# A change to a kernel

A Trainium2 kernel in Tile for eight cores. Each change is traced through the code before it is run; then its result is given, and at the end why.

## The inputs

From the reference program:

~~~python
D_MODEL = 1024
BATCH = 1
SEQ = 512
DEPTH = 1
EPS = 1e-6
NEG_BIG = -1e30
LB_FLOOR = 1e-20
A_HEADS = 4
A_HEAD_DIM = 64
A_KV_LATENT = 128
IDX_HEADS = 4
IDX_DIM = 64
MAX_TOPK = 256
Q_BLOCK = 128
N_BUCKETS = 32
MAX_DISTANCE = 128
B_HEADS = 4
B_DK = 64
B_DV = 64
B_GATE_RANK = 16
B_GATE_TAU = 16.0
C_WIDTH = 256
C_BLOCKS = 4
C_CONV = 4
C_EXP = 8.0
D_HEADS = 4
D_DK = 64
D_DV = 64
CHUNK = 64
N_BRANCH = 4
D_FF = 4 * D_MODEL
IN_SPLITS = (
    A_HEADS * A_HEAD_DIM, A_KV_LATENT, IDX_HEADS * IDX_DIM, IDX_DIM, IDX_HEADS,
    B_HEADS * B_DK, B_HEADS * B_DK, B_HEADS * B_DV, B_GATE_RANK, B_HEADS * B_DV,
    C_WIDTH, C_WIDTH,
    D_HEADS * D_DK, D_HEADS * D_DK, D_HEADS * D_DV, D_HEADS * D_DV,
)
IN_COLS = sum(IN_SPLITS)
kernel_name = 'hybrid_dsa_gla_rglru_hgrn2_block'
_first_inputs = setup_float32
~~~

The reference program's inputs, by name, type and shape, before any split over the cores:

~~~text
x: bfloat16 [1, 512, 1024]
norm1_g: bfloat16 [1, 1024]
w_in: bfloat16 [1, 1024, 3284]
w_gate: bfloat16 [1, 1024, 4096]
b_gate: bfloat16 [1, 4096]
kv_norm_g: bfloat16 [1, 128]
w_uk: bfloat16 [1, 4, 64, 128]
w_uv: bfloat16 [1, 4, 128, 64]
rel_bias: bfloat16 [32, 4]
w_gk2: bfloat16 [1, 16, 256]
b_gk: bfloat16 [1, 256]
gla_norm_g: bfloat16 [1, 64]
conv_w: bfloat16 [1, 4, 256]
conv_b: bfloat16 [1, 256]
w_rg_a: bfloat16 [1, 4, 64, 64]
b_rg_a: bfloat16 [1, 256]
w_rg_x: bfloat16 [1, 4, 64, 64]
b_rg_x: bfloat16 [1, 256]
lru_lambda: bfloat16 [1, 256]
lb_param: bfloat16 [1, 256]
hgrn_norm_g: bfloat16 [1, 64]
w_br_a: bfloat16 [1, 256, 1024]
w_br_b: bfloat16 [1, 256, 1024]
w_br_c: bfloat16 [1, 256, 1024]
w_br_d: bfloat16 [1, 256, 1024]
w_out: bfloat16 [1, 1024, 1024]
norm2_g: bfloat16 [1, 1024]
w_ff1: bfloat16 [1, 1024, 4096]
w_ff2: bfloat16 [1, 4096, 1024]
final_norm_g: bfloat16 [1024]
~~~

## The kernel

This version passes the check below.

~~~python
import math
from contextlib import ExitStack
import ml_dtypes
import numpy as np
import concourse.bass as bass
from concourse import mybir
ACT = mybir.ActivationFunctionType
ALU = mybir.AluOpType
AX = mybir.AxisListType.X
BF = mybir.dt.bfloat16
F32 = mybir.dt.float32
RG = [list(range(8))]
EIGHT = ("core_a", "core_b", "hbm")
NEG = -1e30
EPS = 1e-6
SMALL = [16, 4, 1, 8, 2]
SLOTS = [(256, 0, 0), (128, 0, 1), (64, 1, 0), (32, 1, 1), (16, 2, 0), (8, 2, 1), (4, 3, 0), (2, 3, 1), (1, 4, 0)]
def input_shard_spec():
    return {
        "norm2_g": (None, EIGHT),
        "w_br_a": (None, None, EIGHT),
        "w_br_b": (None, None, EIGHT),
        "w_br_c": (None, None, EIGHT),
        "w_br_d": (None, None, EIGHT),
        "w_out": (None, None, EIGHT),
        "w_ff1": (None, None, EIGHT),
        "w_ff2": (None, EIGHT, None),
    }
def _bucket_onehot():
    n = np.maximum(np.arange(8)[:, None] * 64 + 63 - np.arange(576)[None, :], 0)
    nf = np.maximum(n, 16).astype(np.float32)
    large = 16 + (np.log(nf / np.float32(16)) / np.float32(math.log(8.0)) * np.float32(16)).astype(np.int32)
    b = np.where(n < 16, n, np.minimum(large, 31))
    return (np.arange(32)[None, :, None] == b[:, None, :]).astype(ml_dtypes.bfloat16)
def _tables():
    q = np.arange(8)[:, None, None] * 64 + (63 - np.arange(128) % 64)[None, :, None]
    s = np.arange(512)[None, None, :]
    full = np.where(s <= q, s * -1e-20, NEG).astype(np.float32)
    top = np.concatenate([full[:, :64, :256], full[:, 64:, 256:]], axis=1)
    sel = np.zeros((8, 128, 8), np.float32)
    for c in range(8):
        b = float(c < 4)
        d = 1.0 - b
        sel[c] = [b, d, NEG if b else math.log(1e-20), 1 / 16 if b else 1.0, 0.125 * b + 0.5 * d, 0.5 * d, 0, 0]
    t = np.arange(128)[None, :]
    u = np.arange(128)[:, None]
    mats = [(u > t), (u <= t), np.ones((128, 128), bool)]
    for m in (64, 32, 16, 8, 4, 2, 1):
        same = (u // (2 * m)) == (t // (2 * m))
        ref = (t // (2 * m)) * 2 * m + m - 1
        mats.append(same & (((t <= ref) & (u > t) & (u <= ref)) | ((t > ref) & (u > ref) & (u <= t))))
    mats = np.stack(mats, axis=1).astype(ml_dtypes.bfloat16)
    j = np.arange(128)[:, None] % 32
    i = np.arange(32)[None, :]
    masks = [(j // (2 * m) == i // (2 * m)) & (j % (2 * m) < m) & (i % (2 * m) >= m) for m in SMALL]
    masks.append(j == i)
    masks = np.stack(masks, axis=1).astype(ml_dtypes.bfloat16)
    eye = np.eye(128, dtype=np.float32)
    stack = np.concatenate([np.eye(64), np.eye(64)], axis=0)
    stack = np.concatenate([stack, stack], axis=1).astype(np.float32)
    swap = np.roll(eye, 64, axis=1)
    k = np.arange(128)
    fold = (k[:, None] % 32 == k[None, :] % 32).astype(np.float32)
    consts = np.concatenate([stack, swap, fold], axis=1)
    half = [(k[:, None] // 64 == g) & (k[:, None] % 64 == k[None, :] % 64) for g in range(2)]
    rows = [(k[None, :] // 32 == c) & (k[:64, None] == 32 * h + k[None, :] % 32) for h in range(2) for c in range(4)]
    rows = np.concatenate(rows, axis=1).astype(ml_dtypes.bfloat16)
    eyes = np.concatenate([eye, 2 * eye] + half, axis=1).astype(ml_dtypes.bfloat16)
    cb = np.concatenate([mats.reshape(128, -1), masks.reshape(128, -1)], axis=1)
    return top, sel, cb, consts, eyes, rows
def kernel(tc, ins, outs):
    nc = tc.nc
    pid = nc.partition_id()
    with tc.sbuf_pool(name="sb", bufs=1) as sb, ExitStack() as st:
        _build(tc, nc, pid, ins, outs, sb, st)
def _build(tc, nc, pid, ins, outs, sb, st):
    pools = [sb]
    def T(shape, dt, name, main=False):
        return (sb if main else pools[-1]).tile(shape, dt, name=name)
    def push(name):
        stk = ExitStack()
        pools.append(stk.enter_context(tc.sbuf_pool(name=name, bufs=1, reuse_waits="tile")))
        return stk
    banks = ExitStack()
    psum = {n: banks.enter_context(tc.psum_pool(name="ps" + n, bufs=b)) for n, b in (("a", 3), ("g", 3), ("c", 1), ("h", 1))}
    def PS(shape=(128, 512), dt=F32, pool="a"):
        return psum[pool].tile(list(shape), dt, name="ps" + pool)
    def after(*ins_):
        stk = ExitStack()
        for i in ins_:
            stk.enter_context(tc.issue_after(i.ins))
        return stk
    V, S, G, TE = nc.vector, nc.scalar, nc.gpsimd, nc.tensor
    top_np, sel_np, cb_np, consts_np, eyes_np, rows_np = _tables()
    top_d = nc.inline_tensor(top_np, name="c_top")
    sel_d = nc.inline_tensor(sel_np, name="c_sel")
    cb_d = nc.inline_tensor(cb_np, name="c_cb")
    consts_d = nc.inline_tensor(consts_np, name="c_consts")
    rows_d = nc.inline_tensor(rows_np, name="c_rows")
    eyes_d = nc.inline_tensor(eyes_np, name="c_eyes")
    hot_d = nc.inline_tensor(_bucket_onehot(), name="c_hot")
    isd = pid // 4
    par = pid % 2
    tq = pid // 2
    h4 = pid % 4
    x = ins["x"][0]
    w_in = ins["w_in"][0]
    LN = "natural_log_exp_and_others"
    S.preload_act_table_set(LN)
    YC = T([128, 4, 2, 128], BF, "YC", True)
    YF = T([128, 8, 512], BF, "YF", True)
    YL = YF[0:64]
    YA = T([128, 2, 8, 64], BF, "YA", True)
    M = T([128, 8, 512], BF, "M", True)
    XG = T([128, 8, 512], BF, "XG", True)
    X1 = T([64, 8, 128], BF, "X1", True)
    quad = lambda t, h: t[:, 4 * h : 4 * h + 4, :].rearrange("p a (b f) -> p (a b) f", b=2)
    REC = [quad(M, 0), quad(M, 1)]
    FIN = [quad(YF, 0), quad(YF, 1)]
    early = push("early")
    pre = push("pre")
    xt = T([128, 4, 1024], BF, "xt")
    xs = T([128, 4, 1024], BF, "xs")
    for t in range(4):
        nc.sync.dma_start(out=xt[:, t, :], in_=x[128 * t : 128 * t + 128, :])
    pools.append(pools[1])
    eyes = T([128, 512], BF, "eyes", True)
    eye = eyes[:, 0:128]
    nc.gpsimd.dma_start(out=eyes[:], in_=eyes_d[:])
    rows = T([32, 128], BF, "rows")
    V.memset(rows[:], 0.0)
    n1 = T([8, 128], BF, "n1")
    nc.gpsimd.dma_start(out=n1[:], in_=ins["norm1_g"][0].rearrange("(k p) -> k p", p=128))
    sel = T([128, 8], F32, "sel", True)
    nc.gpsimd.dma_start(out=sel[:], in_=sel_d[bass.ds(pid, 1)].rearrange("a p f -> (a p) f"))
    hot = T([32, 576], BF, "hot")
    nc.gpsimd.dma_start(out=hot[:], in_=hot_d[bass.ds(pid, 1)].rearrange("a p f -> (a p) f"))
    relb = T([32, 4], BF, "relb")
    nc.gpsimd.dma_start(out=relb[:], in_=ins["rel_bias"][:, :])
    wgk2 = T([16, 64], BF, "wgk2")
    bgk = T([1, 64], BF, "bgk")
    nc.gpsimd.dma_start(out=wgk2[:], in_=ins["w_gk2"][0][:, bass.ds(h4 * 64, 64)])
    nc.gpsimd.dma_start(out=bgk[:], in_=ins["b_gk"][:, bass.ds(h4 * 64, 64)])
    nc.gpsimd.dma_start(out=rows[14:18, :], in_=ins["conv_w"][0][:, bass.ds(par * 128, 128)])
    for i, nm in enumerate(("conv_b", "b_rg_a", "b_rg_x", "lru_lambda")):
        nc.gpsimd.dma_start(out=rows[18 + i : 19 + i, :], in_=ins[nm][:, bass.ds(par * 128, 128)])
    nc.gpsimd.dma_start(out=rows[8:9, :], in_=ins["kv_norm_g"][:, :])
    nc.gpsimd.dma_start(out=rows[9:10, :], in_=ins["norm2_g"][:, :])
    nc.gpsimd.dma_start(out=rows[10:14, :], in_=ins["b_gate"][0].rearrange("(n d) -> n d", n=4)[:, bass.ds(pid * 128, 128)])
    def win(name, off, n):
        t = T([128, 8, n], BF, name)
        nc.sync.dma_start(out=t[:], in_=w_in[:, off if isinstance(off, slice) else bass.ds(off, n)].rearrange("(k p) d -> p k d", p=128))
        return t
    wAi = win("wAi", slice(384, 708), 324)
    consts = T([128, 384], F32, "consts", True)
    nc.sync.dma_start(out=consts[:], in_=consts_d[:])
    wlr = win("wlr", slice(1476, 1492), 16)
    wz = T([128, 8, 5, 64], BF, "wz")
    for slot, off in ((0, pid * 64 + 964 + isd * 1296), (2, pid * 64 + 708 + isd * 1296), (3, pid * 64 + 1492 + isd * 1280), (4, pid * 64 + 1220 + isd * 1296)):
        nc.sync.dma_start(out=wz[:, :, slot, :], in_=w_in[:, bass.ds(off, 64)].rearrange("(k p) d -> p k d", p=128))
    topm = T([128, 256], F32, "topm")
    nc.sync.dma_start(out=topm[:], in_=top_d[bass.ds(pid, 1)].rearrange("a p f -> (a p) f"))
    wck = win("wck", slice(256, 384), 128)
    cb = T([128, 10 * 128 + 6 * 32], BF, "cb")
    nc.sync.dma_start(out=cb[:], in_=cb_d[:])
    cmat = cb[:, 0:1280].rearrange("p (n t) -> p n t", n=10)
    masks = cb[:, 1280:1472].rearrange("p (n t) -> p n t", n=6)
    wcx = win("wcx", par * 128 + 1748, 128)
    wrg = {}
    for nm in ("w_rg_a", "w_rg_x"):
        t = T([128, 128], BF, nm)
        G.memset(t[:], 0.0)
        for i in range(2):
            nc.gpsimd.dma_start(
                out=t[64 * i : 64 * i + 64, 64 * i : 64 * i + 64],
                in_=ins[nm][0][bass.ds(par * 2 + i, 1)].rearrange("a i j -> (a i) j"),
            )
        wrg[nm] = t
    wAq = win("wAq", slice(0, 256), 256)
    wuk = T([64, 4, 128], BF, "wuk")
    nc.sync.dma_start(out=wuk[:], in_=ins["w_uk"][0].rearrange("h d c -> d h c"))
    wcy = win("wcy", par * 128 + 2004, 128)
    wg = T([128, 8, 4, 128], BF, "wg", True)
    for n in (1, 3, 0, 2):
        nc.sync.dma_start(
            out=wg[:, :, n, :], in_=ins["w_gate"][0][:, bass.ds(pid * 128 + n * 1024, 128)].rearrange("(k p) d -> p k d", p=128)
        )
    gpair = T([128, 2, 64], BF, "gpair")
    nc.sync.dma_start(out=gpair[:, 0, :], in_=ins["gla_norm_g"][0].partition_broadcast(128))
    nc.sync.dma_start(out=gpair[:, 1, :], in_=ins["hgrn_norm_g"][0].partition_broadcast(128))
    wuv = T([128, 4, 64], BF, "wuv")
    nc.sync.dma_start(out=wuv[:], in_=ins["w_uv"][0].rearrange("h c d -> c h d"))
    wba = T([128, 2, 128], BF, "wba", True)
    wbc = T([128, 2, 128], BF, "wbc", True)
    wbb = T([64, 4, 128], BF, "wbb", True)
    wbd = T([64, 4, 128], BF, "wbd", True)
    nc.sync.dma_start(out=wbc[:], in_=ins["w_br_c"][0].rearrange("(k p) d -> p k d", p=128))
    nc.sync.dma_start(out=wbb[:], in_=ins["w_br_b"][0].rearrange("(k p) d -> p k d", p=64))
    nc.sync.dma_start(out=wbd[:], in_=ins["w_br_d"][0].rearrange("(k p) d -> p k d", p=64))
    nc.sync.dma_start(out=wba[:], in_=ins["w_br_a"][0].rearrange("(k p) d -> p k d", p=128))
    wout = T([128, 8, 128], BF, "wout", True)
    nc.sync.dma_start(out=wout[:], in_=ins["w_out"][0].rearrange("(k p) d -> p k d", p=128))
    wf1 = T([128, 8, 512], BF, "wf1", True)
    nc.sync.dma_start(out=wf1[:], in_=ins["w_ff1"][0].rearrange("(k p) d -> p k d", p=128))
    wf2 = T([128, 4, 1024], BF, "wf2", True)
    nc.sync.dma_start(out=wf2[:], in_=ins["w_ff2"][0].rearrange("(k p) d -> p k d", p=128))
    gfin = T([128, 256], BF, "gfin", True)
    for c in range(4):
        nc.sync.dma_start(
            out=gfin[32 * c : 32 * c + 32, :], in_=ins["final_norm_g"][256 * c : 256 * c + 256].partition_broadcast(32)
        )
    rsel = T([64, 8, 128], BF, "rsel", True)
    nc.sync.dma_start(out=rsel[:].rearrange("p n m -> p (n m)"), in_=rows_d[:])
    epsb = T([128, 1], F32, "epsb", True)
    V.memset(epsb[:], EPS)
    halfs = T([128, 1], F32, "halfs", True)
    V.memset(halfs[:], -0.5)
    tinyb = T([128, 1], F32, "tinyb", True)
    V.memset(tinyb[:], 1e-18)
    ring = st.enter_context(
        tc.collective(
            replica_groups=RG,
            shared_outs=[YC[:], YF[:], YA[:], M[:], XG[:], X1[:]],
            sems=12,
        )
    )
    def send(cc, i, dst, src, **kw):
        inc = cc.remote_dma_broadcast_einops(dst, src, remote_sem=cc.sems[i], **kw)
        cc.wait_inc(cc.sems[i], inc, acquire=[dst])
    def rsqrt(out, ss, n, parts=128):
        S.activation(out, ss, ACT.Ln, bias=epsb[:parts, :], scale=1.0 / n)
        return S.activation(out, out, ACT.Exp, scale=-0.5)
    hand = ExitStack()
    hand.enter_context(tc.manual_schedule(engines={mybir.EngineType.PE}))
    zero = T([128, 512], BF, "zero", True)
    V.memset(zero[:], 0.0)
    def dum(n, w=512):
        for i in range(n):
            TE.matmul(idle[:, 0:w], zero[:, 0:128], zero[:, 0:w], start=True, stop=True)
    idle = PS(pool="h")
    dum(8)
    def mm8(out, lf, rf, n=8, last=True):
        for k in range(n):
            TE.matmul(out, lf(k), rf(k), start=(k == 0), stop=(last and k == n - 1))
    hk = lambda k: hT[:, k, :]
    ss = T([128, 4], F32, "ss")
    rs = T([128, 4], F32, "rs")
    junk = T([128, 1024], BF, "junk", True)
    junk2 = T([128, 1024], BF, "junk2")
    vec = T([128, 32], F32, "vec", True)
    vech = T([128, 32], F32, "vech", True)
    pts = [[PS([128, 4, 256], BF, "ag"[i]) for i in range(2)] for _ in range(2)]
    hT = T([128, 8, 512], BF, "hT")
    vn = T([128, 8], F32, "vn")
    def square(t):
        if t % 2:
            V.scalar_tensor_tensor(junk2[:], xt[:, t, :], 1.0, xt[:, t, :], ALU.mult, ALU.mult, accum_out=ss[:, t : t + 1])
        else:
            S.activation(junk[:], xt[:, t, :], ACT.Square, accum_out=ss[:, t : t + 1])
    def scaled(t):
        rsqrt(rs[:, t : t + 1], ss[:, t : t + 1], 1024)
        V.tensor_scalar(xs[:, t, :], xt[:, t, :], rs[:, t : t + 1], None, ALU.mult)
        trans(t)
    def trans(t):
        for k in range(8):
            TE.transpose(pts[t // 2][k // 4][:, k % 4, 128 * (t % 2) : 128 * (t % 2) + 128], xs[:, t, 128 * k : 128 * k + 128], eye)
    def evac(half):
        o = slice(256 * half, 256 * half + 256)
        for k in (0, 4, 1, 5, 2, 6, 3, 7):
            src = pts[half][k // 4][:, k % 4, :]
            if k >= 4:
                V.tensor_scalar(hT[:, k, o], src, vn[:, k : k + 1], None, ALU.mult)
            else:
                S.activation(hT[:, k, o], src, ACT.Copy, scale=vn[:, k : k + 1])
    with tc.manual_schedule(engines={mybir.EngineType.Activation, mybir.EngineType.DVE}):
        square(0)
        square(1)
        scaled(0)
        scaled(1)
        dum(2)
        square(2)
        square(3)
        scaled(2)
        pv = PS([128, 8], BF, "c")
        TE.transpose(pv[:], n1[:], eyes[:8, :8])
        rsqrt(rs[:, 3:4], ss[:, 3:4], 1024)
        V.tensor_scalar(xs[:, 3, :], xt[:, 3, :], rs[:, 3:4], None, ALU.mult)
        V.tensor_copy(vn[:], pv[:])
        evac(0)
        trans(3)
        dum(4)
        evac(1)
    hTo = T([128, 8, 64], BF, "hTo")
    l_hTo = V.tensor_copy(hTo[:, :, ::-1], hT[:, :, bass.ds(pid * 64, 64)])
    xown = T([128, 4, 128], BF, "xown", True)
    with after(l_hTo):
        V.tensor_copy(xown[:], xt[:, :, bass.ds(pid * 128, 128)])
    pre.close()
    mid = push("mid")
    p_ik = PS([64, 512])
    ko = (0, 4, 1, 5, 2, 6, 3, 7)
    mm8(p_ik[:], lambda k: wAi[:, ko[k], 256:320], lambda k: hT[:, ko[k], :])
    ikT = T([64, 512], BF, "ikT")
    S.activation(ikT[:], p_ik[:], ACT.Copy)
    p_iq = PS([64, 4, 64])
    for h in range(4):
        mm8(p_iq[:, h, :], lambda k: wAi[:, k, 64 * h : 64 + 64 * h], lambda k: hTo[:, k, :])
    iqT = T([64, 4, 64], BF, "iqT")
    V.tensor_copy(iqT[:], p_iq[:])
    p_iw = PS([128, 4])
    for g in range(2):
        mm8(p_iw[64 * g : 64 * g + 64, :], lambda k: hTo[:, k, :], lambda k: wAi[:, k, 320:324])
    iws = T([128, 2], F32, "iws")
    for g in range(2):
        V.tensor_scalar(iws[64 * g : 64 * g + 64, :], p_iw[64 * g : 64 * g + 64, g::2], 1.0 / 16, None, ALU.mult)
    wzf = lambda a: wz[:, :, a, :]
    p_wt = PS([16, 8, 128], BF, "g")
    for k in range(8):
        TE.transpose(p_wt[:, k, :], wlr[:, k, :], eye)
    wlrT = T([16, 8, 128], BF, "wlrT")
    S.activation(wlrT[:], p_wt[:], ACT.Copy)
    selw = T([128, 2, 128], F32, "selw")
    rel = T([128, 2, 512], F32, "rel")
    for p in range(2):
        V.tensor_scalar(selw[:, p, :], consts[:, 0:128], iws[:, p : p + 1], None, ALU.mult)
        ps = PS()
        TE.matmul(ps[:], iqT[:, 2 * p : 2 * p + 2, :].rearrange("d h r -> d (h r)"), ikT[:], start=True, stop=True)
        if p == 0:
            V.tensor_scalar(rel[:, p, :], ps[:], 0.0, None, ALU.max)
        else:
            S.activation(rel[:, p, :], ps[:], ACT.Relu)
    p_kv = PS([128, 4, 128])
    def kv(t):
        mm8(p_kv[:, t, :], lambda k: hT[:, k, 128 * t : 128 * t + 128], lambda k: wck[:, k, :])
    kv(0)
    p_wz = PS([128, 8, 64], F32, "g")
    for k in range(8):
        TE.matmul(p_wz[:, k, :], wlrT[:, k, :], wgk2[:], start=True, stop=True)
    p_top = PS([128, 256])
    for g in range(2):
        for p in range(2):
            TE.matmul(
                p_top[64 * g : 64 * g + 64, :], selw[:, p, 0:64], rel[:, p, 256 * g : 256 * g + 256], start=(p == 0), stop=(p == 1)
            )
    wk0 = T([128, 256], F32, "wk0")
    wk1 = T([128, 256], F32, "wk1")
    V.tensor_tensor(wk0[:], p_top[:], topm[:], ALU.add)
    ones = T([1, 128], BF, "ones")
    G.memset(ones[:], 1.0)
    G.tensor_scalar(bgk[:], bgk[:], sel[0:1, 0:1], None, ALU.mult)
    with after(l_hTo):
        V.tensor_scalar(wzf(1), wzf(0), sel[:, 1:2], None, ALU.mult)
    V.scalar_tensor_tensor(wzf(1), p_wz[:], sel[:, 0:1], wzf(1), ALU.mult, ALU.add)
    with after(l_hTo):
        V.tensor_scalar(wzf(0), wzf(0), sel[:, 0:1], None, ALU.mult)
    p_kz = PS([128, 4, 2, 64], F32, "g")
    for t in range(4):
        ts_ = slice(128 * t, 128 * t + 128)
        mm8(p_kz[:, t].rearrange("p a d -> p (a d)"), lambda k: hT[:, k, ts_], lambda k: wz[:, k, 0:2, :].rearrange("p a d -> p (a d)"), last=False)
        TE.matmul(p_kz[:, t, 1, :], ones[:], bgk[:], start=False, stop=True)
    bv = T([4, 576], BF, "bv")
    for i in range(2):
        pb = PS([4, 288], F32, "ch"[i])
        TE.matmul(pb[:], relb[:], hot[:, 288 * i : 288 * i + 288], start=True, stop=True)
        S.activation(bv[:, 288 * i : 288 * i + 288], pb[:], ACT.Copy)
    bvd = nc.dram_tensor("bvd", [4, 576], BF)
    nc.gpsimd.dma_start(out=bvd[:], in_=bv[:])
    btile = T([128, 2, 512], BF, "btile")
    for p in range(2):
        src = bvd[2 * p, 0:512]
        src = bass.AP(src.tensor, src.offset, [[576, 2], [1, 64], [1, 512]])
        nc.gpsimd.dma_start(out=btile[:, p, :], in_=src)
    pv = PS([128, 32], BF, "c")
    TE.transpose(pv[:], rows[:], eyes[:32, :32])
    V.tensor_copy(vec[:], pv[:])
    G.tensor_scalar(vech[:], vec[:], 0.5, None, ALU.mult)
    sp = T([128, 4], F32, "sp")
    lam = vec[:, 21:22]
    V.scalar_tensor_tensor(sp[:, 0:1], lam, -1.0, lam, ALU.mult, ALU.min)
    S.activation(sp[:, 0:1], sp[:, 0:1], ACT.Exp)
    l_sp = S.activation(sp[:, 0:1], sp[:, 0:1], ACT.Ln, bias=1.0)
    G.tensor_scalar(sp[:, 1:2], lam, -1.0, 0.0, ALU.mult, ALU.max)
    G.tensor_tensor(sp[:, 0:1], sp[:, 0:1], sp[:, 1:2], ALU.add)
    G.tensor_scalar(sp[:, 1:2], sp[:, 0:1], 4.0, None, ALU.mult)
    G.tensor_scalar(sp[:, 2:3], sp[:, 0:1], -4.0, None, ALU.mult)
    G.tensor_scalar(sp[:, 3:4], sp[:, 0:1], -8.0, None, ALU.mult)
    dg = T([128, 4, 128], BF, "dg")
    for j in range(4):
        V.tensor_scalar(dg[:, j, :], eye, vec[:, 14 + j : 15 + j], None, ALU.mult)
    kvs = T([128, 1], F32, "kvs")
    G.tensor_scalar(kvs[:], vec[:, 8:9], 0.125, None, ALU.mult)
    for t in range(1, 4):
        kv(t)
    kss = T([128, 4], F32, "kss")
    krs = T([128, 4], F32, "krs")
    ckn = T([128, 4, 128], BF, "ckn")
    for t in range(4):
        S.activation(junk[:, 0:128], p_kv[:, t, :], ACT.Square, accum_out=kss[:, t : t + 1])
    l_kv = rsqrt(krs[:], kss[:], 128)
    for t in range(4):
        S.activation(ckn[:, t, :], p_kv[:, t, :], ACT.Copy, scale=krs[:, t : t + 1])
    p_qr = PS([128, 4, 2, 64], F32, "g")
    p_v = PS([128, 4, 64], F32, "g")
    def qrv(t):
        ts_ = slice(128 * t, 128 * t + 128)
        mm8(p_qr[:, t].rearrange("p a d -> p (a d)"), lambda k: hT[:, k, ts_], lambda k: wz[:, k, 2:4, :].rearrange("p a d -> p (a d)"))
        mm8(p_v[:, t], lambda k: hT[:, k, ts_], lambda k: wz[:, k, 4, :])
    for t in range(4):
        qrv(t)
    kz = T([128, 4, 2, 64], F32, "kz")
    S.activation(kz[:], p_kz[:], ACT.Copy)
    zz = kz[:, :, 1, :]
    t4 = lambda name, dt=F32: T([128, 4, 64], dt, name)
    az = t4("az")
    S.activation(az[:], zz, ACT.Abs)
    S.activation(az[:], az[:], ACT.Exp, scale=-1.0)
    S.activation(az[:], az[:], ACT.Ln, bias=1.0)
    Ls = t4("Ls")
    V.scalar_tensor_tensor(Ls[:], zz, 0.0, az[:], ALU.min, ALU.subtract)
    fd = t4("fd")
    lhi = t4("lhi", BF)
    V.tensor_scalar(fd[:], Ls[:], sel[:, 2:3], None, ALU.subtract)
    V.scalar_tensor_tensor(fd[:], fd[:], -1.0, fd[:], ALU.mult, ALU.min)
    S.activation(fd[:], fd[:], ACT.Exp)
    l_fd = S.activation(fd[:], fd[:], ACT.Ln, bias=1.0)
    V.scalar_tensor_tensor(lhi[:], Ls[:], sel[:, 2:3], fd[:], ALU.max, ALU.add)
    kd = t4("kd")
    V.tensor_tensor(kd[:], Ls[:], zz, ALU.subtract)
    l_kd = S.activation(kd[:], kd[:], ACT.Exp)
    kk = T([128, 4, 2, 64], BF, "kk")
    V.scalar_tensor_tensor(kk[:, :, 0, :], kd[:], sel[:, 1:2], kz[:, :, 0, :], ALU.mult, ALU.add)
    V.tensor_copy(kk[:, :, 1, :], kk[:, :, 0, :])
    qr = T([128, 4, 2, 64], F32, "qr")
    S.activation(qr[:], p_qr[:], ACT.Copy)
    vv = t4("vv", BF)
    S.activation(vv[:], p_v[:], ACT.Copy)
    with after(l_sp, l_kv, l_fd, l_kd):
        pre2 = S.preload_act_table_set("exp_and_others")
    tanhs = []
    def tanh(out, in_, **kw):
        with after(pre2):
            i = S.activation(out, in_, ACT.Tanh, **kw)
        tanhs.append(i)
        return i
    EE = T([128, 5, 512], BF, "EE")
    kE = T([128, 5, 512], BF, "kE")
    qE = T([128, 5, 512], BF, "qE")
    tqr = T([128, 4, 2, 64], F32, "tqr")
    tanh(tqr[:], qr[:], scale=0.5)
    qm = t4("qm")
    V.tensor_scalar(qm[:], tqr[:, :, 0, :], sel[:, 5:6], sel[:, 4:5], ALU.mult, ALU.add)
    qq = T([128, 4, 2, 64], BF, "qq")
    V.tensor_tensor(qq[:, :, 0, :], qm[:], qr[:, :, 0, :], ALU.mult)
    V.tensor_copy(qq[:, :, 1, :], qq[:, :, 0, :])
    srt = T([128, 128], F32, "srt")
    wk2 = T([128, 256], F32, "wk2")
    cur, nxt, spare = wk0, wk1, wk2
    for i in range(16):
        V.max(srt[:, 8 * i : 8 * i + 8], cur[:])
        if i < 15:
            V.match_replace(nxt[:], srt[:, 8 * i : 8 * i + 8], cur[:], -3e38)
            cur, nxt, spare = nxt, spare, nxt
    def decay(slot):
        ps = PS(pool="g")
        np_ = 0
        for m, sl, cp in SLOTS:
            if sl != slot:
                continue
            np_ = max(np_, 64 * cp + 64)
            for t in range(4):
                if m == 256:
                    ops = [(t, 0 if t < 2 else 1)]
                    if t in (0, 3):
                        ops.append((1 if t == 0 else 2, 2))
                elif m == 128:
                    ops = [(t, t % 2)]
                else:
                    ops = [(t, 3 + (64, 32, 16, 8, 4, 2, 1).index(m))]
                for n, (s_, c_) in enumerate(ops):
                    TE.matmul(
                        ps[64 * cp : 64 * cp + 64, 128 * t : 128 * t + 128], lhi[:, s_, :], cmat[:, c_, :], start=(n == 0), stop=(n == len(ops) - 1)
                    )
        P_ = slice(0, np_)
        S.activation(EE[P_, slot, :], ps[P_, :], ACT.Exp, scale=sel[P_, 3:4])
    gate = T([128, 4, 512], F32, "gate", True)
    gps = {}
    gseq = [(n, k) for n in (0, 1, 3, 2) for k in range(8)]
    def gate_tanh(n):
        tanh(gate[:, n, :], gps[n][:], scale=0.5, bias=vech[:, 10 + n : 11 + n])
    def fill(count):
        for _ in range(count):
            n, k = gseq.pop(0)
            if k == 0:
                gps[n] = PS(pool={0: "h", 1: "c", 3: "g", 2: "a"}[n])
            TE.matmul(gps[n][:], wg[:, k, n, :], hT[:, k, :], start=(k == 0), stop=(k == 7))
            if k == 7:
                gate_tanh(n)
    decay(2)
    decay(3)
    decay(4)
    p_cx = PS(pool="c")
    mm8(p_cx[:], lambda k: wcx[:, k, :], hk)
    xp = T([128, 515], BF, "xp")
    G.memset(xp[:, 0:3], 0.0)
    S.activation(xp[:, 3:515], p_cx[:], ACT.Copy)
    p_ct = PS([128, 512], BF)
    for t in range(4):
        TE.transpose(p_ct[:, 128 * t : 128 * t + 128], ckn[:, t, :], eye)
    ckT = T([128, 512], BF, "ckT")
    S.activation(ckT[:], p_ct[:], ACT.Copy)
    kT = T([128, 512], BF, "kT")
    qT = T([128, 512], BF, "qT")
    for i, (src, dst) in enumerate(((kk, kT), (qq, qT))):
        fill(3 * i)
        ps = PS([128, 512], BF, "g")
        for t in range(4):
            TE.transpose(ps[:, 128 * t : 128 * t + 128], src[:, t].rearrange("p a d -> p (a d)"), eye)
        S.activation(dst[:], ps[:], ACT.Copy)
    decay(0)
    p_aq = PS([64, 4, 64])
    for h in range(4):
        mm8(p_aq[:, h, :], lambda k: wAq[:, k, 64 * h : 64 * h + 64], lambda k: hTo[:, k, :])
    aqT = T([64, 4, 64], BF, "aqT")
    S.activation(aqT[:], p_aq[:], ACT.Copy)
    decay(1)
    p_xc = PS(pool="c")
    for j in range(4):
        TE.matmul(p_xc[:], dg[:, j, :], xp[:, j : j + 512], start=(j == 0), stop=(j == 3))
    xc = T([128, 512], BF, "xc")
    S.activation(xc[:], p_xc[:], ACT.Identity, bias=vec[:, 18:19])
    p_ql = PS([128, 256])
    for h in range(4):
        TE.matmul(p_ql[:, 64 * h : 64 * h + 64], wuk[:, h, :], aqT[:, h, :], start=True, stop=True)
    ql = T([128, 256], BF, "ql")
    S.activation(ql[:], p_ql[:], ACT.Copy, scale=kvs[:])
    for slot in (2, 3, 4, 0, 1):
        P_ = slice(0, 64 if slot == 4 else 128)
        (G if slot in (0, 1, 4) else V).tensor_tensor(kE[P_, slot, :], EE[P_, slot, :], kT[P_, :], ALU.mult)
        V.tensor_tensor(qE[P_, slot, :], EE[P_, slot, :], qT[P_, :], ALU.mult)
    at = T([128, 4, 128], BF, "at")
    G.memset(at[:], 0.0)
    mm = T([128, 6, 4, 32], BF, "mm")
    p_d = []
    def diag(half):
        pd = PS([128, 3, 4, 32], pool="g")
        p_d.append(pd)
        cp = half
        for l3 in range(3):
            l = 3 * half + l3
            for c in range(4):
                for b in range(4):
                    o = slice(128 * c + 32 * b, 128 * c + 32 * b + 32)
                    if l < 5:
                        sl = 2 + l3
                        kl, ql_ = kE[64 * cp : 64 * cp + 64, sl, o], qE[64 * cp : 64 * cp + 64, sl, o]
                    else:
                        kl, ql_ = kT[64:128, o], qT[64:128, o]
                    TE.matmul(pd[32 * b : 32 * b + 32, l3, c, :], kl, ql_, start=True, stop=True, tile_position=(64 * cp, 32 * b))
        V.tensor_tensor(mm[:, 3 * half : 3 * half + 3], pd[:], masks[:, 3 * half : 3 * half + 3, :].unsqueeze(2).to_broadcast([128, 3, 4, 32]), ALU.mult)
    fill(1)
    with tc.high_priority():
        p_sw = PS([128, 128])
        TE.matmul(p_sw[:], consts[:, 128:256], srt[:], start=True, stop=True)
        mrg = T([128, 128], F32, "mrg")
        V.scalar_tensor_tensor(mrg[:], srt[:], NEG / 10, p_sw[:, ::-1], ALU.max, ALU.max)
        thr = T([128, 1], F32, "thr")
        V.tensor_reduce(thr[:], mrg[:], AX, ALU.min)
        pen = T([128, 256], BF, "pen")
        l_pen = V.tensor_scalar(pen[:], wk0[:], thr[:], NEG, ALU.is_lt, ALU.mult)
    tr = T([128, 512], F32, "tr")
    ti = T([128, 512], F32, "ti")
    th = T([128, 512], F32, "th")
    p_ra = PS(pool="c")
    TE.matmul(p_ra[:], wrg["w_rg_a"][:], xc[:], start=True, stop=True)
    tanh(tr[:], p_ra[:], scale=0.5, bias=vech[:, 19:20])
    tanh(th[:], tr[:], scale=sp[:, 1:2], bias=sp[:, 1:2])
    aa = T([128, 512], F32, "aa")
    a2 = T([128, 512], F32, "a2")
    S.activation(a2[:], tr[:], ACT.Exp, scale=sp[:, 3:4], bias=sp[:, 3:4])
    p_lg = []
    for p in range(2):
        ps = PS()
        TE.matmul(ps[:], ql[:, 128 * p : 128 * p + 128], ckT[:], start=True, stop=False)
        TE.matmul(ps[:], eye, btile[:, p, :], start=False, stop=False)
        p_lg.append(ps)
    fill(0)
    with tc.high_priority():
        mx = T([128, 2], F32, "mx")
        sm = T([128, 2], F32, "sm")
        pr = T([128, 2, 512], BF, "pr")
        prT = T([128, 4, 2, 128], BF, "prT")
        for p in range(2):
            for g in range(2):
                TE.matmul(p_lg[p][:, 256 * g : 256 * g + 256], eyes[:, 256 + 128 * g : 384 + 128 * g], pen[:], start=False, stop=(g == 1))
            V.tensor_reduce(mx[:, p : p + 1], p_lg[p][:], AX, ALU.max, negate=True)
            l_pr = S.activation(pr[:, p, :], p_lg[p][:], ACT.Exp, bias=mx[:, p : p + 1], accum_out=sm[:, p : p + 1])
            V.reciprocal(sm[:, p : p + 1], sm[:, p : p + 1])
            l_sc = V.tensor_scalar(pr[:, p, :], pr[:, p, :], sm[:, p : p + 1], None, ALU.mult)
    p_rx = PS(pool="g")
    TE.matmul(p_rx[:], wrg["w_rg_x"][:], xc[:], start=True, stop=True)
    with after(l_pr):
        tanh(ti[:], p_rx[:], scale=0.5, bias=vech[:, 20:21])
    diag(0)
    p_cy = PS([128, 128], F32, "c")
    mm8(p_cy[:], lambda k: wcy[:, k, :], lambda k: hT[:, k, bass.ds(tq * 128, 128)])
    cy = T([128, 128], F32, "cy")
    cy2 = T([128, 128], F32, "cy2")
    with after(l_pr):
        S.activation(cy[:], p_cy[:], ACT.Copy)
        S.activation(cy2[:], p_cy[:], ACT.Square)
    diag(1)
    fill(1)
    prT_of = []
    def probs_t(p):
        with tc.high_priority():
            for t in range(4):
                TE.transpose(p_pt[:, t, p, :], pr[:, p, 128 * t : 128 * t + 128], eye)
            prT_of.append(V.tensor_copy(prT[:, :, p, :], p_pt[:, :, p, :]))
    p_pt = PS([128, 4, 2, 128], BF)
    probs_t(0)
    p256 = PS([128, 2, 256], pool="g")
    for j in range(2):
        TE.matmul(p256[:, j, :], kE[0:64, 0, 128 * j : 128 * j + 128], qE[0:64, 0, 256:512], start=True, stop=True)
    a256 = T([128, 2, 256], BF, "a256")
    pmx = PS([128, 512], pool="g")
    for j in range(2):
        TE.matmul(
            pmx[:, 128 * j : 128 * j + 128],
            kE[64:128, 0, 256 * j : 256 * j + 128],
            qE[64:128, 0, 256 * j + 128 : 256 * j + 256],
            start=True,
            stop=True,
        )
    p32 = pmx[:, 256:384].rearrange("p (c i) -> p c i", c=4)
    for c in range(4):
        for b in range(2):
            o = 128 * c + 64 * b
            TE.matmul(p32[64 * b : 64 * b + 64, c, :], kE[64:128, 1, o : o + 64], qE[64:128, 1, o + 32 : o + 64], start=True, stop=True)
    probs_t(1)
    l_prT = prT_of[1]
    p64 = PS([64, 4, 64], pool="g")
    for c in range(4):
        TE.matmul(p64[:, c, :], kE[0:64, 1, 128 * c : 128 * c + 64], qE[0:64, 1, 128 * c + 64 : 128 * c + 128], start=True, stop=True)
    G.tensor_tensor(mm[:, 0:3], mm[:, 0:3], mm[:, 3:6], ALU.add)
    G.tensor_tensor(mm[:, 0], mm[:, 0], mm[:, 1], ALU.add)
    for b in range(4):
        P_ = slice(32 * b, 32 * b + 32)
        l_at = (V if b > 1 else G).tensor_tensor(at[P_, :, 32 * b : 32 * b + 32], mm[P_, 0], mm[P_, 2], ALU.add)
        l_at0 = l_at if b < 2 else l_at0
    with after(l_pr):
        S.activation(a256[:].rearrange("p a i -> p (a i)"), p256[:].rearrange("p a i -> p (a i)"), ACT.Copy)
        a128 = T([128, 2, 128], BF, "a128")
        S.activation(a128[:].rearrange("p a i -> p (a i)"), pmx[:, 0:256], ACT.Copy)
        for b in range(2):
            S.activation(at[64 * b : 64 * b + 32, :, 64 * b + 32 : 64 * b + 64], p32[64 * b : 64 * b + 32], ACT.Copy)
        S.activation(at[0:64, :, 64:128], p64[:], ACT.Copy)
    with after(l_at0):
        G.tensor_scalar(cy2[:], cy2[:], 0.044715, 1.0, ALU.mult, ALU.add)
    G.tensor_tensor(cy2[:], cy2[:], cy[:], ALU.mult)
    sr = t4("sr")
    G.tensor_scalar(sr[:], tqr[:, :, 1, :], 1.0, None, ALU.add)
    G.tensor_tensor(sr[:], sr[:], qr[:, :, 1, :], ALU.mult)
    gsel = T([128, 2, 64], F32, "gsel")
    G.tensor_scalar(gsel[:, 0, :], gpair[:, 0, :], sel[:, 0:1], 0.5, ALU.mult, ALU.mult)
    G.tensor_scalar(gsel[:, 1, :], gpair[:, 1, :], sel[:, 1:2], 0.5, ALU.mult, ALU.mult)
    G.tensor_tensor(gsel[:, 0, :], gsel[:, 0, :], gsel[:, 1, :], ALU.add)
    G.tensor_tensor(sr[:], sr[:], gsel[:, 0:1, :].to_broadcast([128, 4, 64]), ALU.mult)
    with after(l_pr, *tanhs):
        pre3 = S.preload_act_table_set(LN)
    with after(l_prT):
        V.scalar_tensor_tensor(th[:], a2[:], 1.0, th[:], ALU.add, ALU.mult)
    with tc.high_priority():
        p_ol = PS([128, 256])
        for p in range(2):
            fill(p)
            for t in range(4):
                TE.matmul(p_ol[:, 128 * p : 128 * p + 128], ckn[:, t, :], prT[:, t, p, :], start=(t == 0), stop=(t == 3))
        olT = T([128, 4, 64], BF, "olT")
        l_ol = V.tensor_scalar(olT[:].rearrange("p h r -> p (h r)"), p_ol[:], vec[:, 8:9], None, ALU.mult)
    p_o = PS([128, 4, 64], pool="g")
    for c in range(4):
        ops = [(at[:, c, :], vv[:, c, :])]
        if c % 2:
            ops.append((a128[:, c // 2, :], vv[:, c - 1, :]))
        if c >= 2:
            for j in range(2):
                ops.append((a256[:, j, 128 * (c - 2) : 128 * (c - 2) + 128], vv[:, j, :]))
        for n, (l, r) in enumerate(ops):
            TE.matmul(p_o[:, c, :], l, r, start=(n == 0), stop=(n == len(ops) - 1))
    with tc.high_priority():
        osq = t4("osq")
        with after(pre3):
            l_osq = S.activation(osq[:], p_o[:], ACT.Square)
        oss = T([128, 4], F32, "oss")
        V.tensor_reduce(oss[:], osq[:], AX, ALU.add)
        og = t4("og")
        V.tensor_tensor(og[:], p_o[:], sr[:], ALU.mult)
    fill(1)
    with tc.high_priority():
        p_ya = PS([128, 2, 64])
        for h in range(4):
            g = h % 2
            TE.matmul(p_ya[64 * g : 64 * g + 64, h // 2, :], wuv[:, h, :], olT[:, h, :], start=True, stop=True)
        ya = T([128, 2, 64], BF, "ya", True)
        l_ya = V.tensor_copy(ya[:, :, ::-1], p_ya[:])
    with after(l_osq):
        l_th = S.activation(th[:], th[:], ACT.Ln, bias=tinyb[:])
    with after(l_th):
        S.activation(oss[:], oss[:], ACT.Ln, bias=epsb[:], scale=1.0 / 64)
        l_rs = S.activation(oss[:], oss[:], ACT.Exp, scale=-0.5)
    with after(l_rs):
        l_th = S.activation(th[:], th[:], ACT.Exp, scale=0.5)
    with after(l_th):
        l_ln = [S.activation(aa[:], tr[:], ACT.Exp, scale=sp[:, 2:3], bias=sp[:, 2:3])]
    with after(l_ya):
        V.scalar_tensor_tensor(ti[:], ti[:], 1.0, xc[:], ALU.add, ALU.mult)
    with after(l_pr, *l_ln):
        pre2 = S.preload_act_table_set("exp_and_others")
    tanh(cy2[:], cy2[:], scale=math.sqrt(2 / math.pi))
    with tc.high_priority():
        yt = t4("yt", BF)
        V.tensor_tensor(yt[:], og[:], oss[:].unsqueeze(2).to_broadcast([128, 4, 64]), ALU.mult)
    fill(8)
    p_yt = PS([64, 512], BF, "g")
    for c in range(4):
        TE.transpose(p_yt[:, 128 * c : 128 * c + 128], yt[:, c, :], eye)
    yl = T([64, 512], BF, "yl", True)
    V.tensor_copy(yl[:], p_yt[:])
    with after(l_pen):
        V.scalar_tensor_tensor(cy[:], cy2[:], 1.0, cy[:], ALU.add, ALU.mult)
    for h in range(2):
        o = slice(256 * h, 256 * h + 256)
        with after(l_ya if h else l_prT):
            V.tensor_tensor(th[:, o], th[:, o], ti[:, o], ALU.mult)
            V.tensor_tensor_scan(a2[:, o], aa[:, o], th[:, o], a2[:, 255:256] if h else 0.0, ALU.mult, ALU.add)
    yc = T([128, 128], BF, "yc", True)
    V.scalar_tensor_tensor(yc[:], a2[:, bass.ds(tq * 128, 128)], 0.25, cy[:], ALU.mult, ALU.mult)
    fill(len(gseq) - 8)
    send(ring, 2, YA[:], ya[:], repeat="R p a r -> S p a R r")
    send(ring, 1, YL, yl[:], repeat="R p t -> S p R t")
    send(ring, 0, YC[:].rearrange("p a b t -> p (a b) t"), yc[:], repeat="R p t -> S p R t")
    def branch(n, prods):
        ps = PS(pool={0: "a", 1: "a", 3: "g", 2: "g"}[n])
        for i, (l, r) in enumerate(prods):
            TE.matmul(ps[:], l, r, start=(i == 0), stop=(i == len(prods) - 1))
        return ps
    p_br = {
        0: branch(0, [(wba[:, b, :], YA[:, b, :, :].rearrange("p c r -> p (c r)")) for b in range(2)]),
        1: branch(1, [(wbb[:, h, :], YL[:, h, :]) for h in range(4)]),
        3: branch(3, [(wbd[:, h, :], YL[:, 4 + h, :]) for h in range(4)]),
    }
    fill(len(gseq))
    with after(*tanhs):
        S.preload_act_table_set(LN)
    p_br[2] = branch(2, [(wbc[:, b, :], YC[:, :, b, :]) for b in range(2)])
    idle = PS(pool="h")
    dum(12)
    hand.close()
    mid.close()
    early.close()
    push_late = push("late")
    banks.close()
    psum["a"] = banks.enter_context(tc.psum_pool(name="psl", bufs=8))
    mg = T([128, 4, 512], F32, "mg")
    def gated(n, ps, cs):
        V.scalar_tensor_tensor(mg[:, n, cs], gate[:, n, cs], 1.0, ps[:, cs], ALU.add, ALU.mult)
    mgb = T([128, 512], BF, "mgb")
    HS = [slice(0, 256), slice(256, 512)]
    for h in range(2):
        for n in (0, 1, 3, 2):
            gated(n, p_br[n], HS[h])
            if n:
                dst = mgb if n == 2 else mg[:, 0, :]
                V.tensor_tensor(dst[:, HS[h]], mg[:, 0, HS[h]], mg[:, n, HS[h]], ALU.add)
        send(ring, 3 + h, M[:, :, HS[h]], mgb[:, HS[h]], repeat="R p t -> S p R t")
    perm = lambda v: v.rearrange("p (t r a) -> p r t a", t=2, r=8)
    xg = T([128, 512], BF, "xg")
    x1 = T([128, 512], BF, "x1")
    x1t = T([128, 4, 128], BF, "x1t")
    uT = T([128, 4, 512], BF, "uT")
    Pp = [T([128, 8, 256], BF, f"P{h}") for h in range(2)]
    x1c = [T([128, 256], F32, f"x1c{h}") for h in range(2)]
    x2 = [T([128, 256], F32, f"x2{h}") for h in range(2)]
    fo = [T([128, 256], BF, f"fo{h}") for h in range(2)]
    s1 = T([128, 2, 4], F32, "s1")
    for h in range(2):
        p_x1 = PS([128, 256])
        for k in range(8):
            TE.matmul(p_x1[:], wout[:, k, :], M[:, k, HS[h]], start=(k == 0), stop=False)
        for t in range(2):
            TE.matmul(p_x1[:, 128 * t : 128 * t + 128], xown[:, 2 * h + t, :], eyes[:, 128:256], start=False, stop=(t == 1))
        V.tensor_scalar(perm(xg[:, HS[h]]), p_x1[:].rearrange("p (r t a) -> p r t a", r=8, t=2), vec[:, 9:10], 0.5, ALU.mult, ALU.mult)
        send(ring, 5 + h, XG[:, :, HS[h]], xg[:, HS[h]], repeat="R p t -> S p R t")
        S.activation(perm(x1[:, HS[h]]), p_x1[:].rearrange("p (r t a) -> p r t a", r=8, t=2), ACT.Copy, scale=0.5)
    p_x1t = PS([128, 4, 128], BF)
    for t in range(4):
        TE.transpose(p_x1t[:, t, :], x1[:, 128 * t : 128 * t + 128], eye)
    S.activation(x1t[:], p_x1t[:], ACT.Copy)
    send(ring, 7, X1[:], x1t[:], rearrange="R (S a) t f -> S (t a) R f")
    def ff1(h):
        for f2 in range(2):
            ps = PS([128, 2, 256])
            for i in range(2):
                f = 2 * f2 + i
                mm8(ps[:, i, :], lambda k: wf1[:, k, 128 * f : 128 * f + 128], lambda k: XG[:, k, HS[h]])
            r_ = T([128, 2, 256], BF, f"relu{h}{f2}")
            S.activation(r_[:], ps[:], ACT.Relu)
            V.tensor_tensor(uT[:, 2 * f2 : 2 * f2 + 2, HS[h]], r_[:], r_[:], ALU.mult)
    def ff2(h):
        for t in range(2):
            for c in range(2):
                ps = PS()
                for f in range(4):
                    o = 256 * h + 128 * t
                    TE.matmul(ps[:], uT[:, f, o : o + 128], wf2[:, f, 512 * c : 512 * c + 512], start=(f == 0), stop=(f == 3))
                dst = Pp[h][:].rearrange("p (c t) f -> p t c f", t=2)[:, t, 2 * c : 2 * c + 2, :]
                src = ps[:].rearrange("p (c f) -> p c f", c=2)
                if c:
                    S.activation(dst, src, ACT.Copy)
                else:
                    V.tensor_copy(dst, src)
        send(ring, 8 + h, REC[h], Pp[h][:], rearrange="R (S a) t f -> S (t a) R f")
    def resid(h):
        ps = PS([128, 256])
        for c in range(4):
            TE.matmul(ps[:], rsel[:, 4 * h + c, :], X1[:, 2 * c : 2 * c + 2, :].rearrange("p r f -> p (r f)"), start=(c == 0), stop=(c == 3))
        S.activation(x1c[h][:], ps[:], ACT.Copy)
        S.activation(junk[:, 0:256], x1c[h][:], ACT.Square, accum_out=s1[:, h, 0:1])
    def resid_norm(h):
        pf = PS([128, 1])
        TE.matmul(pf[:], consts[:, 256:384], s1[:, h, 0:1], start=True, stop=True)
        V.tensor_scalar(s1[:, h, 1:2], pf[:], 1.0 / 1024, EPS, ALU.mult, ALU.add)
        V.reciprocal(s1[:, h, 1:2], s1[:, h, 1:2])
    ov = outs[0][0].rearrange("(h r t) (c f) -> h c t r f", h=2, r=8, c=4)
    def final(h):
        ps = PS([128, 256])
        for r in range(8):
            TE.matmul(ps[:], eye, REC[h][:, r, :], start=(r == 0), stop=(r == 7))
        V.scalar_tensor_tensor(x2[h][:], ps[:], s1[:, h, 1:2], x1c[h][:], ALU.mult, ALU.add)
        S.activation(junk[:, 0:256], x2[h][:], ACT.Square, accum_out=s1[:, h, 2:3])
        pf = PS([128, 1])
        TE.matmul(pf[:], consts[:, 256:384], s1[:, h, 2:3], start=True, stop=True)
        S.activation(s1[:, h, 3:4], pf[:], ACT.Ln, bias=epsb[:], scale=1.0 / 1024)
        S.activation(s1[:, h, 3:4], s1[:, h, 3:4], ACT.Exp, scale=-0.5)
        V.scalar_tensor_tensor(fo[h][:], x2[h][:], s1[:, h, 3:4], gfin[:], ALU.mult, ALU.mult)
        send(ring, 10 + h, FIN[h], fo[h][:], repeat="R p f -> S p R f")
        for c in range(4):
            nc.sync.dma_start(out=ov[h, c], in_=FIN[h][32 * c : 32 * c + 32, :, :])
    ff1(0)
    resid(0)
    resid(1)
    ff2(0)
    ff1(1)
    resid_norm(0)
    resid_norm(1)
    ff2(1)
    final(0)
    final(1)
    st.close()
    push_late.close()
    banks.close()
~~~

## The check

Each version is built for the chip and then run in the instruction-level simulator with its race detector on. The run must end, and the outputs must be finite and agree with the reference within bounds. A version can fail by a data race, a semaphore race, a deadlock, NaN or inf, wrong values, a read of memory that it has not written, or a refusal by the build. The simulator fills memory that was never written with NaN and refuses most reads of bytes that still belong to an earlier tile. Tile gives a tile its slot at its first write; tiles of one tag take their slots in the order in which the code first writes them, while other ready work may be reordered; a deadlock over slots is found when the kernel is built.

## Change 1, to the kernel above

~~~diff
--- before.py
+++ after.py
@@ -115,8 +115,8 @@
     XG = T([128, 8, 512], BF, "XG", True)
     X1 = T([64, 8, 128], BF, "X1", True)
     quad = lambda t, h: t[:, 4 * h : 4 * h + 4, :].rearrange("p a (b f) -> p (a b) f", b=2)
-    REC = [quad(M, 0), quad(M, 1)]
-    FIN = [quad(YF, 0), quad(YF, 1)]
+    REC = [quad(YF, 0), quad(M, 1)]
+    FIN = [quad(M, 0), quad(YF, 1)]
     early = push("early")
     pre = push("pre")
     xt = T([128, 4, 1024], BF, "xt")
@@ -209,8 +209,6 @@
         nc.sync.dma_start(
             out=gfin[32 * c : 32 * c + 32, :], in_=ins["final_norm_g"][256 * c : 256 * c + 256].partition_broadcast(32)
         )
-    rsel = T([64, 8, 128], BF, "rsel", True)
-    nc.sync.dma_start(out=rsel[:].rearrange("p n m -> p (n m)"), in_=rows_d[:])
     epsb = T([128, 1], F32, "epsb", True)
     V.memset(epsb[:], EPS)
     halfs = T([128, 1], F32, "halfs", True)
@@ -221,7 +219,7 @@
         tc.collective(
             replica_groups=RG,
             shared_outs=[YC[:], YF[:], YA[:], M[:], XG[:], X1[:]],
-            sems=12,
+            sems=13,
         )
     )
     def send(cc, i, dst, src, **kw):
@@ -766,23 +764,26 @@
         V.scalar_tensor_tensor(mg[:, n, cs], gate[:, n, cs], 1.0, ps[:, cs], ALU.add, ALU.mult)
     mgb = T([128, 512], BF, "mgb")
     HS = [slice(0, 256), slice(256, 512)]
-    for h in range(2):
-        for n in (0, 1, 3, 2):
+    for n in (0, 1, 3, 2):
+        for h in range(2):
             gated(n, p_br[n], HS[h])
             if n:
                 dst = mgb if n == 2 else mg[:, 0, :]
                 V.tensor_tensor(dst[:, HS[h]], mg[:, 0, HS[h]], mg[:, n, HS[h]], ALU.add)
-        send(ring, 3 + h, M[:, :, HS[h]], mgb[:, HS[h]], repeat="R p t -> S p R t")
+            if n == 2:
+                send(ring, 3 + h, M[:, :, HS[h]], mgb[:, HS[h]], repeat="R p t -> S p R t")
     perm = lambda v: v.rearrange("p (t r a) -> p r t a", t=2, r=8)
     xg = T([128, 512], BF, "xg")
     x1 = T([128, 512], BF, "x1")
     x1t = T([128, 4, 128], BF, "x1t")
     uT = T([128, 4, 512], BF, "uT")
     Pp = [T([128, 8, 256], BF, f"P{h}") for h in range(2)]
-    x1c = [T([128, 256], F32, f"x1c{h}") for h in range(2)]
-    x2 = [T([128, 256], F32, f"x2{h}") for h in range(2)]
+    x1c = [T([128, 256], BF, f"x1c{h}") for h in range(2)]
+    x2 = T([128, 256], F32, "x2")
+    res = T([128, 3, 256], F32, "res")
+    resb = T([128, 2, 256], BF, "resb")
     fo = [T([128, 256], BF, f"fo{h}") for h in range(2)]
-    s1 = T([128, 2, 4], F32, "s1")
+    s1 = T([128, 2, 8], F32, "s1")
     for h in range(2):
         p_x1 = PS([128, 256])
         for k in range(8):
@@ -809,43 +810,69 @@
     def ff2(h):
         for t in range(2):
             for c in range(2):
-                ps = PS()
-                for f in range(4):
-                    o = 256 * h + 128 * t
-                    TE.matmul(ps[:], uT[:, f, o : o + 128], wf2[:, f, 512 * c : 512 * c + 512], start=(f == 0), stop=(f == 3))
-                dst = Pp[h][:].rearrange("p (c t) f -> p t c f", t=2)[:, t, 2 * c : 2 * c + 2, :]
-                src = ps[:].rearrange("p (c f) -> p c f", c=2)
-                if c:
-                    S.activation(dst, src, ACT.Copy)
-                else:
-                    V.tensor_copy(dst, src)
+                o = 256 * h + 128 * t
+                last = h and t and c
+                for q in range(2 if last else 1):
+                    n = 256 if last else 512
+                    ps = PS([128, n])
+                    for f in range(4):
+                        w = 512 * c + 256 * q
+                        TE.matmul(ps[:], uT[:, f, o : o + 128], wf2[:, f, w : w + n], start=(f == 0), stop=(f == 3))
+                    d = 2 * c + q
+                    dst = Pp[h][:].rearrange("p (c t) f -> p t c f", t=2)[:, t, d : d + n // 256, :]
+                    src = ps[:].rearrange("p (c f) -> p c f", f=256)
+                    if c and not q:
+                        S.activation(dst, src, ACT.Copy)
+                    else:
+                        V.tensor_copy(dst, src)
         send(ring, 8 + h, REC[h], Pp[h][:], rearrange="R (S a) t f -> S (t a) R f")
     def resid(h):
-        ps = PS([128, 256])
         for c in range(4):
-            TE.matmul(ps[:], rsel[:, 4 * h + c, :], X1[:, 2 * c : 2 * c + 2, :].rearrange("p r f -> p (r f)"), start=(c == 0), stop=(c == 3))
-        S.activation(x1c[h][:], ps[:], ACT.Copy)
+            nc.sync.dma_start(
+                out=x1c[h][32 * c : 32 * c + 32, :], in_=X1[32 * h : 32 * h + 32, 2 * c : 2 * c + 2, :].rearrange("p r f -> p (r f)")
+            )
         S.activation(junk[:, 0:256], x1c[h][:], ACT.Square, accum_out=s1[:, h, 0:1])
     def resid_norm(h):
         pf = PS([128, 1])
         TE.matmul(pf[:], consts[:, 256:384], s1[:, h, 0:1], start=True, stop=True)
         V.tensor_scalar(s1[:, h, 1:2], pf[:], 1.0 / 1024, EPS, ALU.mult, ALU.add)
-        V.reciprocal(s1[:, h, 1:2], s1[:, h, 1:2])
+        V.reciprocal(s1[:, h, 2:3], s1[:, h, 1:2])
     ov = outs[0][0].rearrange("(h r t) (c f) -> h c t r f", h=2, r=8, c=4)
-    def final(h):
+    def rstd(h):
+        pf = PS([128, 1])
+        TE.matmul(pf[:], consts[:, 256:384], s1[:, h, 3:4], start=True, stop=True)
+        S.activation(s1[:, h, 4:5], pf[:], ACT.Ln, bias=epsb[:], scale=1.0 / 1024)
+        S.activation(s1[:, h, 4:5], s1[:, h, 4:5], ACT.Exp, scale=-0.5)
+    def store(h, c):
+        nc.sync.dma_start(out=ov[h, c], in_=FIN[h][32 * c : 32 * c + 32, :, :])
+    def final0():
+        V.tensor_reduce(x2[:], REC[0].rearrange("p r f -> p f r"), AX, ALU.add)
+        V.scalar_tensor_tensor(x2[:], x2[:], s1[:, 0, 2:3], x1c[0][:], ALU.mult, ALU.add)
+        S.activation(junk[:, 0:256], x2[:], ACT.Square, accum_out=s1[:, 0, 3:4])
+        rstd(0)
+        V.scalar_tensor_tensor(fo[0][:], x2[:], s1[:, 0, 4:5], gfin[:], ALU.mult, ALU.mult)
+        send(ring, 10, FIN[0], fo[0][:], repeat="R p f -> S p R f")
+        for c in range(4):
+            store(0, c)
+    def prep1():
+        V.tensor_scalar(res[:, 0, :], x1c[1][:], s1[:, 1, 1:2], None, ALU.mult)
+        V.tensor_copy(resb[:, 0, :], res[:, 0, :])
+        V.tensor_tensor(resb[:, 1, :], res[:, 0, :], resb[:, 0, :], ALU.subtract)
+        V.tensor_scalar(res[:, 2, :], gfin[:], s1[:, 1, 2:3], None, ALU.mult)
+    def final1():
         ps = PS([128, 256])
+        for i in range(2):
+            TE.matmul(ps[:], eye, resb[:, i, :], start=(i == 0), stop=False)
         for r in range(8):
-            TE.matmul(ps[:], eye, REC[h][:, r, :], start=(r == 0), stop=(r == 7))
-        V.scalar_tensor_tensor(x2[h][:], ps[:], s1[:, h, 1:2], x1c[h][:], ALU.mult, ALU.add)
-        S.activation(junk[:, 0:256], x2[h][:], ACT.Square, accum_out=s1[:, h, 2:3])
-        pf = PS([128, 1])
-        TE.matmul(pf[:], consts[:, 256:384], s1[:, h, 2:3], start=True, stop=True)
-        S.activation(s1[:, h, 3:4], pf[:], ACT.Ln, bias=epsb[:], scale=1.0 / 1024)
-        S.activation(s1[:, h, 3:4], s1[:, h, 3:4], ACT.Exp, scale=-0.5)
-        V.scalar_tensor_tensor(fo[h][:], x2[h][:], s1[:, h, 3:4], gfin[:], ALU.mult, ALU.mult)
-        send(ring, 10 + h, FIN[h], fo[h][:], repeat="R p f -> S p R f")
-        for c in range(4):
-            nc.sync.dma_start(out=ov[h, c], in_=FIN[h][32 * c : 32 * c + 32, :, :])
+            TE.matmul(ps[:], eye, REC[1][:, r, :], start=False, stop=(r == 7))
+        S.activation(junk[:, 0:256], ps[:], ACT.Square, scale=s1[:, 1, 2:3], accum_out=s1[:, 1, 3:4])
+        rstd(1)
+        V.scalar_tensor_tensor(fo[1][:], ps[:], s1[:, 1, 4:5], res[:, 2, :], ALU.mult, ALU.mult)
+        for i in range(2):
+            P_ = slice(64 * i, 64 * i + 64)
+            send(ring, 11 + i, FIN[1][P_], fo[1][P_, :], repeat="R p f -> S p R f")
+            store(1, 2 * i)
+            store(1, 2 * i + 1)
     ff1(0)
     resid(0)
     resid(1)
@@ -853,9 +880,10 @@
     ff1(1)
     resid_norm(0)
     resid_norm(1)
+    prep1()
     ff2(1)
-    final(0)
-    final(1)
+    final0()
+    final1()
     st.close()
     push_late.close()
     banks.close()
~~~

### Trace

1. The hunks, in order.
 - REC[0] moves to `quad(YF, 0)` and FIN[0] to `quad(M, 0)`; REC[1] and FIN[1] stay.
 - Tile `rsel` and its load are removed.
 - `sems` goes from 12 to 13.
 - The `gated` loop now has n outside and h inside, with the M send inside `if n == 2`.
 - x1c becomes BF, there is one x2, `res` and `resb` are new, and s1 is [128,2,8].
 - ff2 splits its last PSUM tile in two.
 - resid becomes four DMAs per half, and the reciprocal goes to column 2.
 - final becomes rstd, store, final0, prep1 and final1, with FIN[1] sent in two partition halves on semaphores 11 and 12.
 - prep1 is called before ff2(1).

2. Can a peer's REC[0] land in YF while a core still reads YL? Readers on core B are branches 1 and 3, `YL[:, h, :]` and `YL[:, 4 + h, :]`. Core A sends REC[0] from Pp[0], made from uT half 0, made from `XG[:, k, HS[h]]` for all k, so A holds B's XG half 0. B's xg half 0 needs M half 0, which includes B's own mgb. That mgb adds mg for n=1 and n=3, read from p_br after the branch matmuls finished. The YL reads therefore precede the overwrite. YL writes by third cores precede those reads through semaphore 1.

3. Can a peer's FIN[0] land in M[:, 0:4, :] while B still runs the p_x1 matmuls, half 1 included? Here ff2(0) alone gives only XG half 0, so the link must come from elsewhere. `V.scalar_tensor_tensor(x2[:], x2[:], s1[:, 0, 2:3], x1c[0][:], ...)` reads x1c[0], which is copied from X1 columns 0 to 7, filled by all eight cores on semaphore 7. B sends X1 from x1t, transposed from all four slices of x1, both halves. So B's M reads are done before A has fo[0]. Closed by the x1c operand.

4. Can REC[1] land in M[:, 4:8, :] too early? Half 1 of XG from B covers B's p_x1 half 1. Half 0 is read by earlier matmuls. PSUM tiles of pool "psl" share one tag, so A's first writes go in code order: ff1(0) before ff1(1), and resid_norm(1) before ff2(1). The resid_norm(1) matmul needs s1 from x1c[1], hence X1 from every core, hence both M halves read everywhere. PE matmuls complete in program order, as the Trainium skill's tensor engine page states. The old resid matmuls gave this fence to ff2(0) as well; ff2(0) now targets YF, where step 2 holds without it.

5. Do the four regions collide? REC[0] is YF columns 0:4, FIN[1] is YF 4:8, FIN[0] is M 0:4, REC[1] is M 4:8: all disjoint. FIN[1] in YF 4:8 meets only the branch 3 reads, settled in step 2.

6. Does the DMA resid copy the same values as the matmul did? `rows` was one where m//32 == c and k == 32h + m%32, so output partition 32c+j took X1[32h+j, 2c:2c+2]. The DMA writes `x1c[h][32 * c : 32 * c + 32, :]` from `X1[32 * h : 32 * h + 32, 2 * c : 2 * c + 2, :]`: h=0,c=0 gives partitions 0:32; h=1,c=3 gives 96:128 from rows 32:64, columns 6:8. Both sides are BF, so there is no cast on the sync queue, and the two columns are contiguous. All 128 partitions are written before Square reads them. No other use of `rsel` remains; `rows_d` merely goes unread.

7. Do these DMAs wedge the sync queue? They wait for X1, sent earlier in code by every core, and the stores come after. The cores are symmetric and no X1 send depends on anything later. No cycle in the printed lines; the engine that issues the remote sends is not shown.

8. The gated loop: n=0 fills mg[:,0] for both halves; n=1 and n=3 add into it; n=2 writes mgb half 0, sends semaphore 3, then half 1, semaphore 4. Each half's sum is as before. The later banks wait for the p_br releases, which depend only on these V reads.

9. ff2 loops. h=0,t=0,c=0: last=0, n=512, w=0, d=0, dst slice 0:2, src [128,2,256]. h=1,t=0,c=1: w=512, d=2, slice 2:4, on S. h=1,t=1,c=1: q=0 gives w=512, d=2, slice 2:3, on S; q=1 gives w=768, d=3, slice 3:4, on V. The columns are all covered. The two quarters are separate PSUM tiles, hence separate banks, so S and V do not collide.

10. final0 arithmetic. REC[0] is [128,8,256]; the rearranged read is [128,256,8], reduced over r into an fp32 x2, so there is no low-precision output. Column 1 is ms+eps, column 2 its reciprocal; x2 = sum·r² + x1, the former formula. Columns 3 and 4 hold the square sum and rstd, each written before it is read.

11. final1 arithmetic. res0 = x1·(ms+eps); resb holds its bf16 high part and remainder, so ps = res0 + the REC sum to about 16 bits. Scaled by column 2, that is x2. Square uses `scale=s1[:, 1, 2:3]`, so the statistic is of x2; fo = ps·rstd·(gfin·r²). One accumulation group: start at i=0, stop at r=7. S reads ps first, and V reads it after rstd, which depends on S. One PSUM input per V instruction. `res[:, 1, :]` is never written, but no line reads it.

12. Does the split send reach every store? i=0 sends partitions 0:64 on semaphore 11 and stores c=0,1 (0:64); i=1 sends 64:128 on semaphore 12 and stores c=2,3. Each store's bytes lie inside the acquired dst. Indices 0 to 12 fit 13 semaphores, each used once. A peer's i=1 write goes to other partitions than the i=0 stores read.

13. Space. rsel frees 2048 bytes; the late pool gains 3072 (res) and 1024 (resb), loses 1024 (x1c) and 1024 (x2), and s1 grows by 32. The net is a few tens of bytes, and early and mid are closed by then.

14. Weighing. No fault stays open. The riskiest new access is the peers' FIN[0] write into M, closed by the x1c[0] operand, which carries semaphore 7 from every core. What could still go wrong is a race detector that finds the X1 fence for REC[1] too weak, or a builder rule on partition-offset sends that the page does not print. The forecast is a pass.

Verdict before the run: it passes the check (chance of passing: 82 in 100).

### Result

The version passed the check.

## Why change 1 passed

A near version failed with a data race:

~~~text
concourse.bass_interp.WorkerRaceCondition: Worker process crashed during simulation: 1 (exit code 1), 2 (exit code 1), 3 (exit code 1), 4 (exit code 1), 5 (exit code 1), 6 (exit code 1), 7 (exit code 1), 8 (exit code 1)
Worker 1 raised bass_rust.RaceCondition: Multi-core race on M_120: prior op issued by core 0, current op issued by core 1 (detected on core 0)
WRITE(M_120) without proper synchronization with prior op READ(M_120) which is core 0 PE instruction #1175, but this WRITE is only synchronized with core 0 PE instructions through #1173.
[cut]
~~~

From that version to this one:

~~~diff
--- before.py
+++ after.py
@@ -116,6 +116,6 @@
     X1 = T([64, 8, 128], BF, "X1", True)
     quad = lambda t, h: t[:, 4 * h : 4 * h + 4, :].rearrange("p a (b f) -> p (a b) f", b=2)
-    REC = [quad(M, 0), quad(M, 1)]
-    FIN = [quad(YF, 0), quad(YF, 1)]
+    REC = [quad(YF, 0), quad(M, 1)]
+    FIN = [quad(M, 0), quad(YF, 1)]
     early = push("early")
     pre = push("pre")
~~~

The place that could most easily have broken is the target of the first REC send. `REC[0]`'s data comes from `uT` half 0, which needs only XG half 0 from every core, so it proves only that the peers finished the first `p_x1`. The second `p_x1` still reads `M[:, k, HS[1]]` for k 0 to 7, and `quad(M, 0)` covers columns 0 to 3 at all 512 tokens.

In the kernel before the change, `resid(0)` and `resid(1)` were matmuls on X1 ahead of `ff2(0)`. X1 needs both halves of every core's `x1`, so on the in-order PE they fenced the send. The change moves resid to DMAs, so that fence goes: declaring the count with `cc.wait_inc` holds no engine, this core's accesses of X1 wait for semaphore 7, and those are now DMAs that `ff2(0)` does not depend on.

The near version kept `REC = [quad(M, 0), ...]`. Its message fits: core 1's WRITE(M_120) is ordered with core 0's PE only through #1173, while READ #1175 is open; #1175 is likely a matmul of the second `p_x1`.

Here `REC[0]` lies in YF, whose YL readers are branches 1 and 3, already finished behind `mgb` half 0. `FIN[0]` goes to M only after `x2` used `x1c[0]`, hence X1 from all cores. The rule, that a peer's write needs a chain from the last local read, comes from the code and the message.

On a chip. No chip run of this version is shown, and a pass in the simulator leaves that open.

The trace in hindsight. Steps 2, 3 and 4 decided it. Step 4 gives the key fact: "The old resid matmuls gave this fence to ff2(0) as well; ff2(0) now targets YF". Step 2 closes the YF side through the branch reads, step 3 closes FIN[0] through `x1c[0]`.

Step 13's net recounts to +32 bytes.

The pass settles, for the simulator, step 14's doubts about REC[1]'s fence and about sends at a partition offset, and step 7's about the unseen issuing engine. In step 4, XG half 1 from every core already fences `ff2(1)`, so the X1 argument there is an extra.

To carry over. When a matmul that consumed data from all cores is replaced by a DMA, check each later remote send on that path: find which local reads of the destination it ordered, and whether the remaining inputs of the sent data still cover every one of them.
